# A change to a kernel

A Trainium2 kernel in raw Bass. Each change is traced through the code before it is run; then its result is given, and at the end why.

## The inputs

From the reference program:

~~~python
D_MODEL = 1024
BATCH = 1
SEQ = 256
DEPTH = 2
GMLP_GROUPS = 8
GMLP_GROUP_DIM = 64
GMLP_WIDTH = GMLP_GROUPS * GMLP_GROUP_DIM
CHUNK = 128
MLA_HEADS = 8
QK_NOPE_DIM = 64
QK_ROPE_DIM = 32
V_HEAD_DIM = 64
Q_LORA_RANK = 384
KV_LORA_RANK = 256
QK_HEAD_DIM = QK_NOPE_DIM + QK_ROPE_DIM
MLA_WIDTH = MLA_HEADS * V_HEAD_DIM
ROPE_THETA = 10000.0
Q_BLOCK = 128
IN_SPLITS = (
    GMLP_WIDTH,
    2 * GMLP_WIDTH,
    2 * GMLP_WIDTH + Q_LORA_RANK,
    2 * GMLP_WIDTH + Q_LORA_RANK + KV_LORA_RANK,
    2 * GMLP_WIDTH + Q_LORA_RANK + KV_LORA_RANK + QK_ROPE_DIM,
    2 * GMLP_WIDTH + Q_LORA_RANK + KV_LORA_RANK + QK_ROPE_DIM + D_MODEL,
)
IN_TOTAL = 2 * GMLP_WIDTH + Q_LORA_RANK + KV_LORA_RANK + QK_ROPE_DIM + 2 * D_MODEL
DENSE_FF = 2752
N_EXPERTS = 8
TOP_K = 2
EXPERT_FF = 3584
MOE_BLOCK = 128
N_DENSE = (DEPTH + 1) // 2
N_MOE = DEPTH // 2
EPS = 1e-6
kernel_name = "hybrid_gmlp_mla_moe_block"
_drawn_inputs = setup_inputs
def setup_inputs(seed: int = 0) -> dict:
    key = jax.random.key(seed)
    ks = iter(jax.random.split(key, 32))
    L, D = DEPTH, D_MODEL
    def nrm(shape, scale):
        return jax.random.normal(next(ks), shape, jnp.float32) * scale
    return {
        "x": nrm((BATCH, SEQ, D), 1.0),
        "c": nrm((BATCH, D), 1.0),
        "positions": jnp.broadcast_to(jnp.arange(SEQ, dtype=jnp.int32)[None, :], (BATCH, SEQ)),
        "ada_w": nrm((L, D, 6 * D), D ** -0.5),
        "ada_b": nrm((L, 6 * D), 0.02),
        "norm_mix_pre": 1.0 + nrm((L, D), 0.05),
        "norm_mix_post": 1.0 + nrm((L, D), 0.05),
        "norm_ffn_pre": 1.0 + nrm((L, D), 0.05),
        "norm_ffn_post": 1.0 + nrm((L, D), 0.05),
        "w_in": nrm((L, D, IN_TOTAL), D ** -0.5),
        "gmlp_ln_g": 1.0 + nrm((L, GMLP_WIDTH), 0.05),
        "gmlp_ln_b": nrm((L, GMLP_WIDTH), 0.02),
        "gmlp_ws": nrm((L, GMLP_GROUPS, CHUNK, CHUNK), CHUNK ** -0.5),
        "gmlp_bs": 1.0 + nrm((L, GMLP_GROUPS, CHUNK), 0.02),
        "mla_q_norm": 1.0 + nrm((L, Q_LORA_RANK), 0.05),
        "mla_w_uq": nrm((L, Q_LORA_RANK, MLA_HEADS * QK_HEAD_DIM), Q_LORA_RANK ** -0.5),
        "mla_kv_norm": 1.0 + nrm((L, KV_LORA_RANK), 0.05),
        "mla_w_ukv": nrm((L, KV_LORA_RANK, MLA_HEADS * (QK_NOPE_DIM + V_HEAD_DIM)), KV_LORA_RANK ** -0.5),
        "w_branch_a": nrm((L, GMLP_WIDTH, D), GMLP_WIDTH ** -0.5),
        "w_branch_b": nrm((L, MLA_WIDTH, D), MLA_WIDTH ** -0.5),
        "w_out": nrm((L, D, D), D ** -0.5),
        "ffn_w_gate": nrm((N_DENSE, D, DENSE_FF), D ** -0.5),
        "ffn_w_up": nrm((N_DENSE, D, DENSE_FF), D ** -0.5),
        "ffn_w_down": nrm((N_DENSE, DENSE_FF, D), DENSE_FF ** -0.5),
        "moe_router": nrm((N_MOE, D, N_EXPERTS), D ** -0.5),
        "moe_router_bias": nrm((N_MOE, N_EXPERTS), 0.01),
        "moe_w1": nrm((N_MOE, N_EXPERTS, D, EXPERT_FF), D ** -0.5),
        "moe_w3": nrm((N_MOE, N_EXPERTS, D, EXPERT_FF), D ** -0.5),
        "moe_w2": nrm((N_MOE, N_EXPERTS, EXPERT_FF, D), EXPERT_FF ** -0.5),
    }
def setup_inputs(seed=0):
    import zlib
    import numpy as np
    out = dict(_drawn_inputs(seed))
    spreads = {}
    factors = {'mla_q_norm': 5.888, 'gmlp_ln_b': 2.67}
    for name, (base, spread) in spreads.items():
        noise = np.random.default_rng([zlib.crc32(name.encode()), seed]).standard_normal(out[name].shape)
        drawn = base * np.exp(spread * noise) if base else spread * noise
        out[name] = __import__('jax').numpy.asarray(drawn.astype(out[name].dtype))
    for name, factor in factors.items():
        out[name] = (out[name] * factor).astype(out[name].dtype)
    return out
~~~

## The kernel

This version passes the check below. Parts that the changes do not touch are left out, as marked.

~~~python
from contextlib import ExitStack
import numpy as np
import concourse.bass as bass
from concourse import mybir
P = 128
D = 1024
SEQ = 256
T = SEQ // P
K = D // P
L = 2
GROUPS, GDIM = 8, 64
GW = GROUPS * GDIM
HEADS, NOPE, ROPE, VD = 8, 64, 32, 64
# ... lines 14 to 17 left out
HALF = ROPE // 2
THETA = 10000.0
FF_DENSE = 2752
FT = (FF_DENSE + P - 1) // P
FG = FT // 2
LASTROW = (FT * P - FF_DENSE)
EXPERTS = 8
FF_EXP = 3584
GRP = 512
NG = FF_EXP // GRP
SPARE = 3
ITEMS = EXPERTS + SPARE
CH = 2048
NRAW, NSPLIT = 7, 3
PER_ITEM = 6 * NG
# ... lines 33 to 38 stand in the diff
ALU = mybir.AluOpType
ACT = mybir.ActivationFunctionType
AX = mybir.AxisListType.X
SH_M, SC_M, G_M, SH_F, SC_F, G_F = range(6)
COL_C = 0
# ... lines 44 to 68 left out
WEIGHTS = mixer_chunks(0) + ffn_chunks() + mixer_chunks(1)
CHUNK = {name: s for s, (name, _, _, _) in enumerate(WEIGHTS)}
NW = len(WEIGHTS)
# ... lines 72 to 95 left out
def spot(kind, g, half=1, first=False):
    if kind == "w2":
        c = 6 * (g + 1) + 4 + half
    else:
        c = 6 * g + (0 if kind == "w1" else 2) + half
    return c if first and c < 4 else c - 2
# ... lines 102 to 115 left out
def build(nc, A, out):
    with ExitStack() as ctx:
        def sb(name, shape, dt=f32):
            return ctx.enter_context(nc.sbuf_tensor(name, shape, dt))
        def sem(name):
            return ctx.enter_context(nc.semaphore(name))
        raw = sb("raw", [P, NRAW, CH])
        hi = sb("hi", [P, NSPLIT, CH], f32r)
        lo = sb("lo", [P, NSPLIT, CH], f32r)
        x = sb("x_tok", [P, T, D])
        r2 = sb("r2", [P, T * D])
        r3 = sb("r3", [P, T * D])
        r4 = sb("r4", [P, 4 * 512])
        r5 = sb("r5", [P, T * HEADS * VD])
        r6 = sb("r6", [P, 2 * HEADS * SEQ])
        r7 = sb("r7", [P, D])
        gate_m = sb("gate_m", [P, D])
        acc = sb("ada_acc", [P, D])
        hTh, hTl = (sb(n, [P, K, SEQ], f32r) for n in ("hT_hi", "hT_lo"))
        bTh, bTl = (sb(n, [P, K, SEQ], f32r) for n in ("bT_hi", "bT_lo"))
        cols = sb("cols", [P, COLS])
        cact = sb("silu_c", [P, K])
        AB = sb("scale_shift", [P, 2 * L, 2, K])
        ident = sb("ident", [P, P])
        ones = sb("ones", [P, P])
        before = sb("before", [P, P])
        mask = sb("mask", [P, 2 * P])
        slots = sb("slots", [P, P])
        pos_i, posf = sb("pos_i", [P, T], i32), sb("posf", [P, T])
        inv = sb("inv_freq", [P, HALF])
        cosT, sinT = (sb(n, [P, T, HALF]) for n in ("cos", "sin"))
        ms, rstd = sb("mean_sq", [P, 4]), sb("rstd", [P, 4])
        bn, mv = sb("bn", [P, T, 6]), sb("mean_var", [P, T, 2])
        small = sb("small", [P, 4])
        warm = sb("warm", [P, 1])
        mx, nmx = sb("mx", [P, 6, 4]), sb("neg_max", [P, 6, 4])
        psum_p, rinv = sb("sum_p", [P, 6, 4]), sb("rinv", [P, T, HEADS])
        rope_t = sb("rope_t", [P, 2, T * HALF])
        lt_mask = sb("lt_mask", [P, EXPERTS, EXPERTS])
        spare_no = sb("spare_no", [P, SPARE, EXPERTS])
# ... lines 156 to 162 stand in the diff
        v_g = r2[:, 0:T * GW].rearrange("p (t d) -> p t d", t=T)
        u_g = r2[:, T * GW:2 * T * GW].rearrange("p (t d) -> p t d", t=T)
        scratch = r3[:, 0:T * D].rearrange("p (t d) -> p t d", t=T)
        hf = r3[:, 0:K * SEQ].rearrange("p (k s) -> p k s", k=K)
        NQ = T * (HEADS + 1) * QKD
        qk = r3[:, 0:NQ].rearrange("p (t h d) -> p t h d", t=T, h=HEADS + 1)
        k_tok = r4[:, 0:T * HEADS * QKD].rearrange("p (t h d) -> p t h d", t=T, h=HEADS)
        pT = r3[:, 0:4 * 512].rearrange("p (u s) -> p u s", u=4)
        lat = r4[:, 0:T * LATC * P].rearrange("p (t d) -> p t d", t=T)
        S = r4[:, :].rearrange("p (u s) -> p u s", u=4)
        v_tok = r5[:, :].rearrange("p (t d) -> p t d", t=T)
        qT = r6[0:QKD, 0:HEADS * SEQ].rearrange("p (h s) -> p h s", h=HEADS)
        kT = r6[0:QKD, HEADS * SEQ:2 * HEADS * SEQ].rearrange("p (h s) -> p h s", h=HEADS)
        ln_g, ln_b = r6[:, HEADS * SEQ:HEADS * SEQ + GW], r6[:, HEADS * SEQ + GW:HEADS * SEQ + 2 * GW]
# ... lines 177 to 186 stand in the diff
        def col(at, n=1):
            return cols[:, at:at + n]
        consts_in, small_in = sem("consts_in"), sem("small_in")
        x_in = sem("x_in")
        raw_full = [sem(f"raw_full{i}") for i in range(NRAW)]
        hi_done = sem("hi_done")
        raw_done = sem("raw_done")
        used = sem("used")
        ws_in, ln_in, post_m_in, post_f_in = (sem(n) for n in ("ws_in", "ln_in", "post_m_in", "post_f_in"))
        pool_setup, ws_masked = sem("pool_setup"), sem("ws_masked")
        cact_ready = sem("cact_ready")
        ada_acc, ada_full, ada_used = sem("ada_acc"), sem("ada_full"), sem("ada_used")
        ang_ready, rope_ready = sem("ang_ready"), sem("rope_ready")
        var_ready, rstd_ready = sem("var_ready"), sem("rstd_ready")
        sq_done, diag_ready, xt_full = (sem(n) for n in ("sq_done", "diag_ready", "xt_full"))
        hf_ready, hth_ready, ht_ready = sem("hf_ready"), sem("hth_ready"), sem("ht_ready")
        lat_copied, vu_done, lat_ready, latT_full = (sem(n) for n in ("lat_copied", "vu_done", "lat_ready", "latT_full"))
        latTh_ready, latT_ready = sem("latTh_ready"), sem("latT_ready")
        attn_copied, qk_ready = sem("attn_copied"), sem("qk_ready")
        qT_full, kT_full, qT_copied, kT_copied = (sem(n) for n in ("qT_full", "kT_full", "qT_copied", "kT_copied"))
        vn_ready, z_full, uz_ready = sem("vn_ready"), sem("z_full"), sem("uz_ready")
        sc_full, s_ready, nmx_ready, p_ready = (sem(n) for n in ("sc_full", "s_ready", "nmx_ready", "p_ready"))
        pT_full, pT_copied, o_full, o_ready = (sem(n) for n in ("pT_full", "pT_copied", "o_full", "o_ready"))
        brT_full, brTh_ready, brT_ready = sem("brT_full"), sem("brTh_ready"), sem("brT_ready")
        sig_done, mg_done, mth_ready, mt_ready = (sem(n) for n in ("sig_done", "mg_done", "mth_ready", "mt_ready"))
        y_full, x_done, sum_ready = sem("y_full"), sem("x_done"), sem("sum_ready")
        silu_done, hb_done, hbh_ready, hb_ready = (sem(n) for n in ("silu_done", "hb_done", "hbh_ready", "hb_ready"))
        router_full, ex_in, ex_done, sel_ready, count_full, pos_ready, gates_ready, route_ready = (
            sem(n) for n in ("router_full", "ex_in", "ex_done", "sel_ready", "count_full", "pos_ready", "gates_ready",
                             "route_ready"))
# ... lines 217 to 224 stand in the diff
        def _(sp):
            sp.dma_start(cols[:, :], A["cols"]).then_inc(consts_in, 16)
            for r, (kind, n, q) in enumerate(STREAM):
                if r >= NRAW:
                    sp.wait_ge(raw_done, r - NRAW + 1)
                if kind == "ada":
# ... lines 231 to 238 left out
            def item_loads(i, chunks, expert):
                for c, kind, g, half, before_ in chunks:
                    sp.wait_ge(raw_done, i * PER_ITEM + (NR + c - NRAW + 1))
                    e = expert - 1 if before_ else expert
                    src = A["moe_" + kind]
                    src = src[e, g, half] if isinstance(e, int) else \
                        src[bass.ds(e, 1), g, half, :, :].rearrange("e p n -> p (e n)")
# ... lines 246 to 252 left out
            spare = sp.value_load(info[0:1, ITEMS:ITEMS + 1], min_val=0, max_val=SPARE)
            with sp.If(spare > 0):
                with sp.Fori(EXPERTS, ITEMS) as i:
                    with sp.If(i < spare + EXPERTS):
                        expert = sp.value_load(info[0:1, bass.ds(i, 1)], min_val=0, max_val=EXPERTS - 1)
# ... lines 258 to 263 left out
        def _(pool):
# ... lines 265 to 271 left out
            def load_post(dst, name, l, s):
                pool.dma_start(dst[:, :], A[name][l:l + 1].to_broadcast([P, D])).then_inc(s, 16)
            def mask_ws(l):
                pool.wait_ge(ws_in, 16 * (l + 1))
                pool.affine_select(out=ws, in_=ws, compare_op=ALU.is_ge, fill=0.0, base=0,
                                   pattern=[[0, GROUPS], [1, P]], channel_multiplier=-1).then_inc(ws_masked, 1)
            pool.memset(warm[:, :], 1.0).then_inc(p_step, 1)
            pool.memset(ident[:, :], 0.0).then_inc(p_step, 1)
            pool.memset(ones[:, :], 1.0).then_inc(p_step, 1)
            pool.memset(before[:, :], 1.0).then_inc(p_step, 1)
            pool.memset(mask[:, :], 0.0).then_inc(p_step, 1)
            pool.memset(lt_mask[:, :, :], 1.0).then_inc(p_step, 1)
            for j in range(SPARE):
                pool.memset(spare_no[:, j, :], float(j)).then_inc(p_step, 1)
            for f in range(HALF):
                value = float(np.float32(1.0) / np.float32(THETA) ** np.float32(2.0 * f / ROPE))
# ... lines 288 to 294 stand in the diff
                               pattern=[[1, P]], channel_multiplier=-1).then_inc(pool_setup, 1)
            pool.affine_select(out=mask[:, P:2 * P], in_=mask[:, P:2 * P], compare_op=ALU.is_ge, fill=NEG, base=0,
                               pattern=[[-1, P]], channel_multiplier=1).then_inc(pool_setup, 1)
            pool.affine_select(out=lt_mask[:, :, :], in_=lt_mask[:, :, :], compare_op=ALU.is_gt, fill=0.0, base=0,
                               pattern=[[1, EXPERTS], [-1, EXPERTS]], channel_multiplier=0).then_inc(pool_setup, 1)
            pool.tensor_copy(slots[:, :], slots_i).then_inc(pool_setup, 1)
            pool.tensor_copy(eidx[:, :], eidx_i).then_inc(pool_setup, 1)
            def link(ins):
# ... lines 303 to 315 stand in the diff
                m = pool.tensor_scalar(ang[:, t, :], inv[:, :], posf[:, t:t + 1], None, ALU.mult)
            link(m)
            for dst, quarter in ((cosT, 0.25), (sinT, 0.0)):
                r, turn = (rope_t[:, z, 0:T * HALF].rearrange("p (t d) -> p t d", t=T) for z in range(2))
                link(pool.tensor_scalar(dst[:, :, :], ang[:, :, :], 1.0 / TWO_PI, quarter, ALU.mult, ALU.add))
                link(pool.tensor_scalar(dst[:, :, :], dst[:, :, :], BIG, None, ALU.add))
                link(pool.tensor_scalar(dst[:, :, :], dst[:, :, :], -BIG, None, ALU.add))
                for c, src in ((C1, ang[:, :, :]), (C2, r), (C3, r)):
                    link(pool.tensor_scalar(turn, dst[:, :, :], -c, None, ALU.mult))
                    link(pool.tensor_tensor(r, src, turn, ALU.add))
                link(pool.tensor_scalar(r, r, quarter * TWO_PI, LIMIT, ALU.add, ALU.min))
# ... lines 327 to 339 left out
            pool.wait_ge(x_done, 2 * T)
            load_ws(1)
            load_ln(1)
            mask_ws(1)
# ... lines 344 to 350 stand in the diff
            def hi_part(s):
                r = RAW_OF["w", s, 0]
                e = WEIGHTS[s][3]
                act.wait_ge(raw_full[r % NRAW], 16 * (r // NRAW + 1))
                if s >= NSPLIT:
                    act.wait_ge(used, s - NSPLIT + 1)
                act.activation(hi[:, s % NSPLIT, 0:e], raw[:, r % NRAW, 0:e], ACT.Copy).then_inc(hi_done, 1)
            def upto(name, ahead=2):
                while done[0] < min(CHUNK[name] + ahead + 1, NW):
                    hi_part(done[0])
                    done[0] += 1
            def need(name):
                act.wait_ge(used, CHUNK[name] + 1)
            def item_hi(i, lo_c, hi_c):
                for c in range(lo_c, hi_c):
                    slot, s = (NR + c) % NRAW, (NW + c) % NSPLIT
                    act.wait_ge(raw_full[slot], i * (16 * PER_ITEM // NRAW) + 16 * ((NR + c) // NRAW + 1))
                    act.wait_ge(used, i * PER_ITEM + (NW + c - NSPLIT + 1))
                    act.activation(hi[:, s, :], raw[:, slot, :], ACT.Copy).then_inc(hi_done, 1)
            roots, xs = [0], [0]
            def root(n, at=0):
                roots[0] += 1
                act.wait_ge(var_ready, roots[0])
                act.activation(rstd[:, at:at + n], ms[:, at:at + n], ACT.Sqrt).then_inc(rstd_ready, 1)
            def square(src, t, at):
                act.activation(scratch[:, t, :].rearrange("p (c s) -> p c s", c=2), src, ACT.Square, scale=D ** -0.5,
# ... lines 377 to 398 left out
            act.wait_ge(p_step, 1)
# ... lines 400 to 405 left out
            def mixer(l):
# ... lines 407 to 424 left out
                for kk in range(LATC):
                    act.wait_ge(latT_full, 3 * l + kk // 2 + 1)
                    at = COL_QN + l * QC + kk if kk < QC else COL_KVN + l * KC + kk - QC
                    act.activation(bTh[:, kk, :], ps[:, [5, 6, 0][kk // 2], (kk % 2) * SEQ:(kk % 2 + 1) * SEQ],
                                   ACT.Identity, scale=col(at)).then_inc(latTh_ready, 1)
# ... lines 430 to 493 left out
            def ffn():
                h_hi(1)
                for j in range(FG):
                    upto(f"fu{j}")
                    need(f"fu{j}")
                    for i in (2 * j, 2 * j + 1):
                        if i >= 4:
                            act.wait_ge(hb_ready, i - 3)
                        act.activation(r4[:, (i % 4) * SEQ:(i % 4 + 1) * SEQ], ps[:, i % 3, 0:SEQ], ACT.Silu).then_inc(silu_done, 1)
                    for i in (2 * j, 2 * j + 1):
                        act.wait_ge(hb_done, i + 1)
                        if i >= K:
                            act.wait_ge(used, CHUNK[f"fd{(i - K) // 2}"] + 1)
                        act.activation(bTh[:, i % K, :], r4[:, (i % 4) * SEQ:(i % 4 + 1) * SEQ], ACT.Copy).then_inc(hbh_ready, 1)
# ... lines 508 to 518 left out
            act.activation(r4[:, 1024:1024 + T * EXPERTS], r4[:, 1024:1024 + T * EXPERTS], ACT.Exp).then_inc(ex_done, 1)
            def gather_hi(i, par, h):
                act.wait_ge(m_xf, i * 2 + h + 1)
                act.activation(hTh[:, 4 * h:4 * h + 4, par * P:(par + 1) * P],
                               r3[:, 512 * h:512 * h + 512].rearrange("p (k s) -> p k s", k=4), ACT.Copy).then_inc(m_xh, 1)
            def hidden_hi(i, g):
                act.wait_ge(m_t, i * NG + g + 1)
                act.activation(bTh[:, 0:4, 0:P], ps[:, 6, :].rearrange("p (c s) -> p c s", c=4), ACT.Copy).then_inc(m_hh, 1)
# ... lines 527 to 532 stand in the diff
                        gather_hi(i, par, h)
                    if not ahead:
                        item_hi(i, 0, 2)
                at = [(3 if ahead else 2) if first else 0]
                def upto_c(c):
                    item_hi(i, at[0], c + 1)
                    at[0] = max(at[0], c + 1)
                for g in range(NG):
# ... lines 541 to 547 stand in the diff
                    if g:
# ... lines 549 to 556 stand in the diff
                        gather_hi(i + 1, 1 - par, g - (NG - 2))
# ... lines 558 to 563 stand in the diff
                item(j * 2 + 1, 1, False, True)
                item(j * 2 + 2, 0, False, True)
            item(EXPERTS - 1, 1, False, False)
            drain(EXPERTS - 1)
            act.wait_ge(route_ready, 1)
            spare = act.value_load(info[0:1, ITEMS:ITEMS + 1], min_val=0, max_val=SPARE)
# ... lines 570 to 576 left out
            for t in range(T):
                square(y_exp[:, t, :].rearrange("p (c s) -> p c s", c=2), t, t)
                root(1, t)
        @block.vector
        def _(dve):
            steps = [0]
            def link(ins):
                steps[0] += 1
                ins.then_inc(v_step, 1)
                dve.wait_ge(v_step, steps[0])
            done, sums, gates = [0], [0], [0]
            def acc_of(a):
                return r5 if a == 1 else acc
# ... lines 590 to 614 left out
            def ada_use(a, half):
# ... lines 616 to 619 left out
                if v in (G_M, G_F):
# ... lines 621 to 623 left out
                    dve.tensor_tensor(g, ps[:, 7, :], g, ALU.mult).then_inc(ada_used, 1)
# ... lines 625 to 628 left out
                dve.tensor_tensor(what, ps[:, 7, 0:K], bias, ALU.add).then_inc(ada_used, 1)
# ... lines 630 to 656 left out
            def item_lo(i, lo_c, hi_c):
                for c in range(lo_c, hi_c):
                    slot, s = (NR + c) % NRAW, (NW + c) % NSPLIT
                    dve.wait_ge(hi_done, i * PER_ITEM + (NW + c + 1))
# ... lines 661 to 668 left out
            def diagonal(t):
                dve.tensor_scalar(diag[:, t, :], ident[:, :], rstd[:, T + t:T + t + 1], None, ALU.mult).then_inc(diag_ready, 1)
# ... lines 671 to 703 left out
            def residual(n, t):
                dve.scalar_tensor_tensor(x[:, t, :], y_sb[:, t, :], rstd[:, t:t + 1], x[:, t, :], ALU.mult, ALU.add).then_inc(x_done, 1)
# ... lines 706 to 723 left out
            def mixer(l):
# ... lines 725 to 738 left out
                for kk in range(LATC):
                    dve.wait_ge(latTh_ready, LATC * l + min(kk - kk % 2 + 2, LATC))
                    at = COL_QN + l * QC + kk if kk < QC else COL_KVN + l * KC + kk - QC
                    dve.scalar_tensor_tensor(bTl[:, kk, :], ps[:, [5, 6, 0][kk // 2], (kk % 2) * SEQ:(kk % 2 + 1) * SEQ],
                                             col(at), bTh[:, kk, :].bitcast(f32), ALU.mult, ALU.subtract).then_inc(latT_ready, 1)
# ... lines 744 to 792 left out
                for u in range(6):
# ... lines 794 to 799 left out
                    dve.tensor_tensor(sv, ps[:, [2, 3, 4, 5, 6, 0][u], :].rearrange("p (h s) -> p h s", h=heads), mb, ALU.add).then_inc(s_ready, 1)
                    dve.wait_ge(s_ready, 6 * l + u + 1)
                    link(dve.reduce_max(mx[:, u, 0:heads], sv, AX))
                    dve.tensor_scalar(nmx[:, u, 0:heads], mx[:, u, 0:heads], -(QKD ** -0.5), None, ALU.mult).then_inc(nmx_ready, 1)
                upto(f"m{l}.ukv")
                for t in range(T):
# ... lines 806 to 812 left out
                    dve.tensor_tensor(o_tok[:, t, :].rearrange("p (h d) -> p h d", h=HEADS), ps[:, 2 + t, :].rearrange("p (h d) -> p h d", h=HEADS),
                                      rinv[:, t, :].unsqueeze(2).to_broadcast([P, HEADS, VD]), ALU.mult).then_inc(o_ready, 1)
# ... lines 815 to 824 left out
                for j in range(4):
# ... lines 826 to 828 left out
                    dve.wait_ge(used, CHUNK[f"m{l}.ab{j}"] + 1)
                    for m_ in range(2):
# ... lines 831 to 834 left out
                        dve.tensor_tensor(merged[:, mm, :], sg[:, 0:SEQ], sg[:, SEQ:2 * SEQ], ALU.add).then_inc(mg_done, 1)
# ... lines 836 to 840 left out
            def ffn():
                h_part(1)
                for j in range(FG):
                    upto(f"fu{j}")
                    for i in (2 * j, 2 * j + 1):
                        a = r4[:, (i % 4) * SEQ:(i % 4 + 1) * SEQ]
                        dve.wait_ge(silu_done, i + 1)
                        dve.tensor_tensor(a, a, ps[:, i % 3, SEQ:2 * SEQ], ALU.mult).then_inc(hb_done, 1)
# ... lines 849 to 894 left out
            dve.tensor_scalar(slot, slot, -1.0, None, ALU.add).then_inc(pos_ready, 1)
            dve.wait_ge(pos_ready, 1)
            def gates():
                dve.wait_ge(ex_done, 1)
                link(dve.tensor_tensor(ex, ex, sel, ALU.mult))
                link(dve.reduce_sum(small[:, T:2 * T], ex, AX))
                link(dve.reciprocal(small[:, T:2 * T], small[:, T:2 * T]))
                for t in range(T):
                    m = dve.tensor_scalar(gate_tab[:, t, 0:E], ex[:, t, :], small[:, T + t:T + t + 1], None, ALU.mult)
                m.then_inc(gates_ready, 1)
                dve.wait_ge(gates_ready, 1)
            def spares():
# ... lines 907 to 910 left out
                link(dve.tensor_tensor(ee, lt_mask[:, :, :], ov.unsqueeze(1).to_broadcast([P, E, E]), ALU.mult))
                link(dve.reduce_sum(orank, ee, AX))
                link(dve.tensor_tensor(one, spare_no[:, :, :], orank.unsqueeze(1).to_broadcast([P, SPARE, E]), ALU.is_equal))
                link(dve.tensor_tensor(one, one, ov.unsqueeze(1).to_broadcast([P, SPARE, E]), ALU.mult))
                link(dve.tensor_tensor(which, one, eidx[:, :].unsqueeze(1).to_broadcast([P, SPARE, E]), ALU.mult))
                dve.reduce_sum(info_f[:, E:ITEMS], which, AX)
                for t in range(T):
                    m = dve.scalar_tensor_tensor(w3[:, t], pos_tab[:, t, 0:E].unsqueeze(1).to_broadcast([P, SPARE, E]), 1.0 - P,
                                                 one, ALU.add, ALU.mult)
                link(m)
                link(dve.reduce_sum(pos_tab[:, :, E:ITEMS], w3, AX))
                link(dve.tensor_scalar(pos_tab[:, :, E:ITEMS], pos_tab[:, :, E:ITEMS], -1.0, None, ALU.add))
                for t in range(T):
                    m = dve.tensor_tensor(w3[:, t], gate_tab[:, t, 0:E].unsqueeze(1).to_broadcast([P, SPARE, E]), one, ALU.mult)
                link(m)
                link(dve.reduce_sum(gate_tab[:, :, E:ITEMS], w3, AX))
# ... lines 927 to 955 stand in the diff
                for kk in range(4):
                    k = 4 * h + kk
                    m = dve.tensor_scalar(r3[:, k * P:(k + 1) * P], ps[:, bank, kk * P:(kk + 1) * P],
                                          AB[:, 3, 0, k:k + 1], AB[:, 3, 1, k:k + 1], ALU.mult, ALU.add)
                m.then_inc(m_xf, 1)
            def gathered_lo(i, par, h):
                dve.wait_ge(m_xh, i * 2 + h + 1)
                at = slice(par * P, (par + 1) * P)
                dve.tensor_tensor(hTl[:, 4 * h:4 * h + 4, at], r3[:, 512 * h:512 * h + 512].rearrange("p (k s) -> p k s", k=4),
                                  hTh[:, 4 * h:4 * h + 4, at].bitcast(f32), ALU.subtract).then_inc(m_x, 1)
            def hidden(i, g, first):
                a = hs[g]
                dve.wait_ge(m_silu, i * NG + g + 1)
                dve.wait_ge(used, i * PER_ITEM + (NW + spot("w3", g, 1, first) + 1))
                dve.tensor_tensor(a, a, ps[:, 2 + g % 2, :], ALU.mult).then_inc(m_hb, 1)
            def hidden_lo(i, g):
                dve.wait_ge(m_hh, i * NG + g + 1)
                dve.tensor_tensor(bTl[:, 0:4, 0:P], ps[:, 6, :].rearrange("p (c s) -> p c s", c=4),
# ... lines 974 to 982 stand in the diff
                    if ahead:
# ... lines 984 to 995 stand in the diff
                at = [(3 if ahead else 2) if first else 0]
                def upto_c(c):
                    item_lo(i, at[0], c + 1)
                    at[0] = max(at[0], c + 1)
                for g in range(NG):
                    upto_c(spot("w1", g, 1, first) + 2)
                    if g:
# ... lines 1003 to 1019 stand in the diff
            def drain(i):
# ... lines 1021 to 1027 stand in the diff
                item(j * 2 + 1, 1, False, True)
                item(j * 2 + 2, 0, False, True)
            item(EXPERTS - 1, 1, False, False)
            drain(EXPERTS - 1)
            spare = dve.value_load(info[0:1, ITEMS:ITEMS + 1], min_val=0, max_val=SPARE)
# ... lines 1033 to 1038 left out
            post(3, [y_exp[:, t, :].rearrange("p (c s) -> p c s", c=2) for t in range(T)], gate_f, False)
        @block.tensor
        def _(pe):
            summed, gates = [0], [0]
            def three(o, wh, wl, mh, ml, first, last):
                pe.matmul(o, wh, mh, start=first, stop=False)
                pe.matmul(o, wh, ml, start=False, stop=False)
                return pe.matmul(o, wl, mh, start=False, stop=last)
            def ada_sum(a, half):
# ... lines 1048 to 1056 left out
                if v in (G_M, G_F):
                    m = pe.matmul(ps[:, 7, :], ones[:, :], acc[:, half * 512:(half + 1) * 512], start=True, stop=True)
# ... lines 1059 to 1067 left out
            def finish(name, m):
                m.then_inc(used, 1)
# ... lines 1070 to 1231 left out
            def ffn():
                h_turn(1)
                def down(j):
                    wh, wl = chunk(f"fd{j}")
                    pe.wait_ge(hb_ready, 2 * j + 2)
                    for t in range(T):
                        for half in range(2):
                            for i in (2 * j, 2 * j + 1):
                                rows = slice(LASTROW if i == FT - 1 else 0, P)
# ... lines 1241 to 1277 left out
            sel = r4[:, 1024 + T * EXPERTS:1024 + 2 * T * EXPERTS].rearrange("p (t e) -> p t e", t=T)
# ... lines 1279 to 1285 left out
            m.then_inc(count_full, 1)
            def gather(i, part, bank=7):
                for kk in range(4):
                    k = 4 * part + kk
                    for t in range(T):
# ... lines 1291 to 1296 stand in the diff
                    return hi[:, (NW + c) % NSPLIT, :], lo[:, (NW + c) % NSPLIT, :]
                def up(kind, g):
                    for half in range(2):
                        if kind == "w1" and g == 0:
                            pe.wait_ge(m_x, i * 2 + half + 1)
                        wh, wl = part(spot(kind, g, half, first))
                        for kk in range(4):
                            k = 4 * half + kk
                            w = slice(kk * GRP, (kk + 1) * GRP)
                            at = slice(par * P, (par + 1) * P)
                            m = three(ps[:, (0 if kind == "w1" else 2) + g % 2, :], hTh[:, k, at], hTl[:, k, at],
                                      wh[:, w], wl[:, w], k == 0, k == K - 1)
# ... lines 1309 to 1315 stand in the diff
                    gather(i, 0)
                    gather(i, 1, 6)
                else:
                    pe.wait_ge(m_silu, i * NG)
                for g in range(NG):
                    up("w1", g)
                    if g:
                        turn(i, g - 1)
                    elif not first:
# ... lines 1325 to 1357 stand in the diff
                    m = pe.transpose(ps[:, 6, c * P:(c + 1) * P], hs[g][:, c * P:(c + 1) * P], ident[:, :])
                m.then_inc(m_t, 1)
            def down(i, g, c0):
                pe.wait_ge(m_h, i * NG + g + 1)
                for half in range(2):
                    n = c0 + half
                    pe.wait_ge(raw_done, i * PER_ITEM + (NR + n + 1))
                    wh, wl = hi[:, (NW + n) % NSPLIT, :], lo[:, (NW + n) % NSPLIT, :]
                    for cc in range(2):
                        c = 2 * half + cc
                        for q in range(2):
                            w = slice(cc * D + q * 512, cc * D + (q + 1) * 512)
                            m = three(ps[:, 4 + q, :], bTh[:, c, 0:P], bTl[:, c, 0:P], wh[:, w], wl[:, w],
                                      g == 0 and c == 0, g == NG - 1 and c == 3)
# ... lines 1372 to 1378 stand in the diff
            def drain(i):
# ... lines 1380 to 1386 stand in the diff
            with pe.Fori(0, EXPERTS // 2 - 1) as j:
                item(j * 2 + 1, 1, False, True)
                item(j * 2 + 2, 0, False, True)
            item(EXPERTS - 1, 1, False, False)
            drain(EXPERTS - 1)
            spare = pe.value_load(info[0:1, ITEMS:ITEMS + 1], min_val=0, max_val=SPARE)
# ... lines 1393 to 1397 left out
OUT_SHAPE = (1, SEQ, D)
# ... lines 1399 to 1408 left out
def lay_out(i):
    w_in = i["w_in"]
    u, v, cq, kr, ga, gb = np.split(w_in, np.cumsum([GW, GW, QR, KVR + ROPE, D]), axis=-1)
# ... lines 1412 to 1417 left out
    w_ada = i["ada_w"].reshape(L, 4, 2, P, 6, D).transpose(0, 4, 1, 3, 2, 5).reshape(L, 6, 4, P, CH)
# ... lines 1419 to 1451 left out
~~~

## The check

Each version is built for the chip and then run in the instruction-level simulator with its race detector on. The run must end, and the outputs must be finite and agree with the reference within bounds. A version can fail by a data race, a semaphore race, a deadlock, NaN or inf, wrong values, a read of memory that it has not written, or a refusal by the build. The simulator fills memory that was never written with NaN and refuses most reads of bytes that still belong to an earlier tile.

## Change 1, to the kernel above

~~~diff
--- before.py
+++ after.py
@@ -33,6 +33,7 @@
 EPS = 1e-6
 NEG = -1.0e30
 LAG_SUM, LAG_USE = 3, 6
+SETUP = 10 + SPARE + HALF
 f32 = mybir.dt.float32
 f32r = mybir.dt.float32r
 i32 = mybir.dt.int32
@@ -156,7 +157,14 @@
         rb = sb("router_bias", [P, EXPERTS])
         eidx = sb("expert_idx", [P, EXPERTS])
         pos_tab, gate_tab = (sb(n, [P, T, ITEMS]) for n in ("pos_tab", "gate_tab"))
-        pg = sb("pg", [P, 2, T])
+        pg = sb("pg", [P, T])
+        vals = sb("slot_vals", [P, T, 4])
+        held = sb("slot_held", [P, 2, 4])
+        dump, ndump = sb("dump_row", [P, 1]), sb("neg_dump_row", [P, 1])
+        gidx, sidx = sb("gather_row", [P, 1], i32), sb("scatter_row", [P, 2], i32)
+        srow = sb("scatter_row_f", [P, 1])
+        rows_x = nc.dram_tensor("rows_x", [SEQ, D], f32, kind="Internal").ap()
+        rows_y = nc.dram_tensor("rows_y", [SEQ + P, D], f32, kind="Internal").ap()
         info = sb("info", [P, ITEMS + 1], i32)
         ps = ctx.enter_context(nc.psum_tensor("ps", [P, 8, 512], f32))
         y_sb = r2[:, :].rearrange("p (t d) -> p t d", t=T)
@@ -177,10 +185,13 @@
         o_tok = r6[:, 0:T * GW].rearrange("p (t d) -> p t d", t=T)
         merged = r6[:, HEADS * SEQ:2 * HEADS * SEQ].rearrange("p (k s) -> p k s", k=K)
         y_exp = r6[:, 0:T * D].rearrange("p (t d) -> p t d", t=T)
+        xn = r6[:, T * D:2 * T * D].rearrange("p (t d) -> p t d", t=T)
+        x_rows = acc
         ws = r7[:, :].rearrange("p (g t) -> p g t", g=GROUPS)
         gate_f = r7
         diag = r4[:, 4 * 512 - T * P:].rearrange("p (t s) -> p t s", t=T)
         slots_i, eidx_i = r4[:, 0:P].bitcast(i32), r4[:, P:P + EXPERTS].bitcast(i32)
+        tok_i = r4[:, P + EXPERTS:P + EXPERTS + T].bitcast(i32)
         ang = r4[:, 2 * P:2 * P + T * HALF].rearrange("p (t d) -> p t d", t=T)
         hs = [(r2 if g == NG - 1 else r3)[:, at:at + GRP] for g in range(NG)
               for at in [0 if g == NG - 1 else 1024 + GRP * (g % 2)]]
@@ -217,8 +228,11 @@
         m_pos, m_gath, m_xf, m_xh, m_x = (sem(n) for n in ("m_pos", "m_gath", "m_xf", "m_xh", "m_x"))
         m_gt, m_gtc, m_silu, m_hb, m_t, m_hh, m_h = (sem(n) for n in ("m_gt", "m_gtc", "m_silu", "m_hb", "m_t", "m_hh", "m_h"))
         m_yc, m_sc, m_acc = sem("m_yc"), sem("m_sc"), sem("m_acc")
+        xn_ready, xn_out, y_zero = sem("xn_ready"), sem("xn_out"), sem("y_zero")
+        first_hot, idx_full, idx_ready = sem("first_hot"), sem("idx_full"), sem("idx_ready")
+        rows_in, rows_out, y_in = sem("rows_in"), sem("rows_out"), sem("y_in")
         out_done = sem("out_done")
-        v_step, v_loop = sem("v_step"), sem("v_loop")
+        v_step, v_loop, v_rows = sem("v_step"), sem("v_loop"), sem("v_rows")
         p_step = sem("p_step")
         block = ctx.enter_context(nc.Block())
         @block.sync
@@ -288,7 +302,9 @@
                 pool.memset(inv[:, f:f + 1], value).then_inc(p_step, 1)
             pool.iota(slots_i, pattern=[[1, P]], base=0, channel_multiplier=0).then_inc(p_step, 1)
             pool.iota(eidx_i, pattern=[[1, EXPERTS]], base=0, channel_multiplier=0).then_inc(p_step, 1)
-            pool.wait_ge(p_step, 8 + SPARE + HALF)
+            pool.iota(tok_i, pattern=[[P, T]], base=0, channel_multiplier=1).then_inc(p_step, 1)
+            pool.memset(vals[:, :, :], 1.0).then_inc(p_step, 1)
+            pool.wait_ge(p_step, SETUP)
             pool.affine_select(out=ident[:, :], in_=ident[:, :], compare_op=ALU.not_equal, fill=1.0, base=0,
                                pattern=[[-1, P]], channel_multiplier=1).then_inc(pool_setup, 1)
             pool.affine_select(out=before[:, :], in_=before[:, :], compare_op=ALU.is_gt, fill=0.0, base=0,
@@ -303,13 +319,16 @@
                 steps[0] += 1
                 ins.then_inc(p_step, 1)
                 pool.wait_ge(p_step, steps[0])
-            steps = [8 + SPARE + HALF]
+            steps = [SETUP]
             TWO_PI = 2.0 * np.pi
             C1 = 6.28125
             C2 = float(np.round((TWO_PI - C1) * 2 ** 20) / 2 ** 20)
             C3 = float(TWO_PI - C1 - C2)
             BIG = 1.5 * 2.0 ** 23
             LIMIT = float(np.nextafter(np.float32(np.pi), np.float32(0)))
+            pool.tensor_copy(vals[:, :, 0], tok_i)
+            pool.tensor_scalar(dump[:, :], tok_i[:, 0:1], float(SEQ), None, ALU.add)
+            pool.tensor_scalar(ndump[:, :], tok_i[:, 0:1], -1.0, -float(SEQ), ALU.mult, ALU.add)
             pool.wait_ge(small_in, 32)
             link(pool.tensor_copy(posf[:, :], pos_i[:, :]))
             for t in range(T):
@@ -344,7 +363,23 @@
             pool.wait_ge(z_full, 2 * T)
             load_post(gate_f, "post_f", 1, post_f_in)
             pool.wait_ge(mt_ready, 2 * T)
-            pool.memset(r6[:, 0:T * D], 0.0).then_inc(m_acc, 1)
+            pool.memset(r6[:, 0:T * D], 0.0).then_inc(y_zero, 1)
+            pool.wait_ge(y_zero, 1)
+            pool.dma_start(rows_y[0:SEQ].rearrange("(t p) d -> p t d", p=P), y_exp).then_inc(rows_out, 16)
+            pool.wait_ge(xn_ready, 1)
+            pool.dma_start(rows_x.rearrange("(t p) d -> p t d", p=P), xn).then_inc(xn_out, 16)
+            pool.wait_ge(xn_out, 16)
+            for i in range(EXPERTS):
+                if i + 1 < EXPERTS:
+                    pool.wait_ge(idx_ready, i + 2)
+                    pool.indirect_dma_start(out=x_rows[:, :], out_offset=None, in_=rows_x,
+                                            in_offset=bass.IndirectOffsetOnAxis(ap=gidx[:, 0:1], axis=0)).then_inc(rows_in, 16)
+                    pool.wait_ge(rows_out, 16 * (i + 1))
+                    pool.wait_ge(m_yc, i + 1)
+                    pool.indirect_dma_start(out=rows_y, out_offset=bass.IndirectOffsetOnAxis(ap=sidx[:, i % 2:i % 2 + 1], axis=0),
+                                            in_=r5[:, :], in_offset=None, compute_op=ALU.add).then_inc(rows_out, 16)
+            pool.wait_ge(rows_out, 16 * EXPERTS)
+            pool.dma_start(y_exp, rows_y[0:SEQ].rearrange("(t p) d -> p t d", p=P)).then_inc(y_in, 16)
         @block.scalar
         def _(act):
             done = [0]
@@ -527,6 +562,11 @@
             def copy_y(i, last):
                 act.wait_ge(used, i * PER_ITEM + (NW + last + 1))
                 act.activation(r5[:, :].rearrange("p (c s) -> p c s", c=2), ps[:, 4:6, :], ACT.Copy).then_inc(m_yc, 1)
+            def weighted_y(i, par, last):
+                act.wait_ge(used, i * PER_ITEM + (NW + last + 1))
+                act.wait_ge(rows_out, (i + 1) * 16)
+                act.activation(r5[:, :].rearrange("p (c s) -> p c s", c=2), ps[:, 4:6, :], ACT.Identity,
+                               scale=held[:, par, 2:3]).then_inc(m_yc, 1)
             def item(i, par, first, ahead):
                 if first:
                     for h in range(2):
@@ -541,7 +581,7 @@
                     c = spot("w1", g, 1, first)
                     if g == 1 and not first:
                         upto_c(c + 1)
-                        copy_y(i - 1, spot("w2", NG - 1))
+                        weighted_y(i - 1, 1 - par, spot("w2", NG - 1))
                     upto_c(min(c + 2, PER_ITEM - 1))
                     act.wait_ge(used, i * PER_ITEM + (NW + c + 1))
                     act.activation(hs[g], ps[:, g % 2, :], ACT.Silu).then_inc(m_silu, 1)
@@ -549,8 +589,8 @@
                         hidden_hi(i, g - 1)
                     elif not first:
                         hidden_hi(i - 1, NG - 1)
-                    if g == 3:
-                        act.wait_ge(m_gt, i + 1)
+                    if g == 3 and not ahead:
+                        act.wait_ge(m_gt, i - (EXPERTS - 2))
                         act.activation(r4[:, 512:512 + SEQ], ps[:, 7, 0:SEQ], ACT.Copy).then_inc(m_gtc, 1)
                     if ahead and g >= NG - 2:
                         upto_c(min(c + 3, PER_ITEM - 1))
@@ -558,6 +598,8 @@
                 upto_c(PER_ITEM - 1)
             def drain(i):
                 hidden_hi(i, NG - 1)
+                if isinstance(i, int):
+                    act.wait_ge(rows_out, 16 * (i + 1))
                 copy_y(i, PER_ITEM - 1)
             item(0, 0, True, True)
             with act.Fori(0, EXPERTS // 2 - 1) as j:
@@ -927,29 +969,36 @@
                 dve.tensor_copy(info[:, :], info_f).then_inc(route_ready, 1)
                 dve.wait_ge(route_ready, 1)
             def one_hot(t, value):
-                return dve.tensor_scalar(r4[:, t * P:(t + 1) * P], slots[:, :], pg[:, 0, t:t + 1], value, ALU.is_equal, ALU.mult)
+                return dve.tensor_scalar(r4[:, t * P:(t + 1) * P], slots[:, :], pg[:, t:t + 1], value, ALU.is_equal, ALU.mult)
             def gate_hot(t):
-                return dve.tensor_scalar(r4[:, 256 + t * P:256 + (t + 1) * P], slots[:, :], pg[:, 0, t:t + 1], pg[:, 1, t:t + 1],
+                return dve.tensor_scalar(r4[:, 256 + t * P:256 + (t + 1) * P], slots[:, :], pg[:, t:t + 1], vals[:, t, 2:3],
                                          ALU.is_equal, ALU.mult)
-            def select(i):
-                dve.tensor_copy(pg[:, 0, :], pos_tab[:, :, bass.ds(i, 1)].rearrange("p t o -> p (t o)"))
-                dve.tensor_copy(pg[:, 1, :], gate_tab[:, :, bass.ds(i, 1)].rearrange("p t o -> p (t o)")).then_inc(v_loop, 1)
+            def select(i, by_row):
+                dve.tensor_copy(pg[:, :], pos_tab[:, :, bass.ds(i, 1)].rearrange("p t o -> p (t o)"))
+                dve.tensor_copy(vals[:, :, 2], gate_tab[:, :, bass.ds(i, 1)].rearrange("p t o -> p (t o)")).then_inc(v_loop, 1)
                 dve.wait_ge(v_loop, i + 1)
                 for t in range(T):
-                    one_hot(t, rstd[:, T + t:T + t + 1])
+                    one_hot(t, 1.0 if by_row else rstd[:, T + t:T + t + 1])
                     m = gate_hot(t)
                 m.then_inc(m_pos, 1)
             def select_first():
-                link(dve.tensor_copy(pg[:, 0, :], pos_tab[:, :, 0]))
+                link(dve.tensor_copy(pg[:, :], pos_tab[:, :, 0]))
                 for t in range(T):
                     m = one_hot(t, rstd[:, T + t:T + t + 1])
                 m.then_inc(m_pos, 1)
                 gates()
-                dve.tensor_copy(pg[:, 1, :], gate_tab[:, :, 0]).then_inc(v_loop, 1)
+                dve.tensor_copy(vals[:, :, 2], gate_tab[:, :, 0]).then_inc(v_loop, 1)
                 dve.wait_ge(v_loop, 1)
-                for t in range(T):
-                    m = gate_hot(t)
-                m.then_inc(gates_ready, 1)
+            def rows(i, par, later=True):
+                dve.wait_ge(idx_full, i + 1)
+                if later:
+                    dve.wait_ge(rows_out, i * 16)
+                dve.tensor_copy(gidx[:, :], ps[:, 7, 0:1])
+                dve.tensor_copy(held[:, par, :], ps[:, 7, 0:4]).then_inc(v_rows, 1)
+                dve.wait_ge(v_rows, 2 * i + 1)
+                dve.scalar_tensor_tensor(srow[:, :], held[:, par, 1:2], ndump[:, :], held[:, par, 0:1], ALU.mult, ALU.add).then_inc(v_rows, 1)
+                dve.wait_ge(v_rows, 2 * i + 2)
+                dve.tensor_scalar(sidx[:, par:par + 1], srow[:, :], dump[:, :], None, ALU.add).then_inc(idx_ready, 1)
             def gathered(i, h, first):
                 dve.wait_ge(m_gath, i * 2 + h + 1)
                 bank = 6 if first and h else 7
@@ -974,9 +1023,11 @@
                                   bTh[:, 0:4, 0:P].bitcast(f32), ALU.subtract).then_inc(m_h, 1)
             def add_y(i, q, bank=7):
                 ya = y_exp[:, q // 2, (q % 2) * 512:(q % 2 + 1) * 512]
-                if q == 0:
-                    dve.wait_ge(m_acc, i * 4 + 1)
-                dve.wait_ge(m_sc, i * 4 + q + 1)
+                if q == 0 and isinstance(i, int):
+                    dve.wait_ge(y_in, 16)
+                elif q == 0:
+                    dve.wait_ge(m_acc, (i - (EXPERTS - 1)) * 4)
+                dve.wait_ge(m_sc, (i - (EXPERTS - 1)) * 4 + q + 1)
                 dve.tensor_tensor(ya, ya, ps[:, bank, :], ALU.add).then_inc(m_acc, 1)
             def item(i, par, first, ahead):
                 if first:
@@ -984,12 +1035,18 @@
                         select_first()
                         item_lo(0, 2, 3)
                     else:
-                        dve.wait_ge(m_gt, i)
-                        select(i)
+                        dve.wait_ge(m_gt, i - (EXPERTS - 1))
+                        select(i, False)
                     for h in range(2):
                         gathered(i, h, True)
                         gathered_lo(i, par, h)
                     if ahead:
+                        for t in range(T):
+                            m = one_hot(t, 1.0)
+                        m.then_inc(first_hot, 1)
+                        for t in range(T):
+                            m = dve.tensor_scalar(xn[:, t, :], x[:, t, :], rstd[:, T + t:T + t + 1], None, ALU.mult)
+                        m.then_inc(xn_ready, 1)
                         spares()
                     else:
                         item_lo(i, 0, 2)
@@ -1003,17 +1060,16 @@
                         hidden_lo(i, g - 1)
                     elif not first:
                         hidden_lo(i - 1, NG - 1)
-                    if not first and g in (1, 2):
-                        add_y(i - 1, 2 * g - 2)
-                    if ahead and g == 4:
-                        dve.wait_ge(m_gt, i + 1)
-                        select(i + 1)
+                    if ahead and g == 2:
+                        select(i + 1, True)
                     if ahead and g >= NG - 2:
                         gathered(i + 1, g - (NG - 2), False)
                     upto_c(spot("w3", g, 1, first) + 2)
                     hidden(i, g, first)
-                    if not first and g in (1, 2):
-                        add_y(i - 1, 2 * g - 1)
+                    if first and ahead and g == 1:
+                        rows(i, par, False)
+                    if ahead and g == 3:
+                        rows(i + 1, 1 - par)
                     if ahead and g >= NG - 2:
                         gathered_lo(i + 1, 1 - par, g - (NG - 2))
                 upto_c(PER_ITEM - 1)
@@ -1021,7 +1077,7 @@
                 hidden_lo(i, NG - 1)
                 for q in range(4):
                     add_y(i, q, DRAIN[q])
-                dve.wait_ge(m_acc, i * 4 + 5)
+                dve.wait_ge(m_acc, (i - (EXPERTS - 1)) * 4 + 4)
                 dve.memset(small[:, 0:1], 0.0)
             item(0, 0, True, True)
             with dve.Fori(0, EXPERTS // 2 - 1) as j:
@@ -1291,6 +1347,15 @@
                         m = pe.matmul(ps[:, bank, kk * P:(kk + 1) * P], x[:, t, k * P:(k + 1) * P], r4[:, t * P:(t + 1) * P],
                                       start=(t == 0), stop=(t == T - 1))
                 m.then_inc(m_gath, 1)
+            def slot_rows():
+                for t in range(T):
+                    m = pe.matmul(ps[:, 7, 0:4], r4[:, t * P:(t + 1) * P], vals[:, t, :], start=(t == 0), stop=(t == T - 1))
+                m.then_inc(idx_full, 1)
+            def turn_rows(part):
+                for kk in range(4):
+                    k = 4 * part + kk
+                    m = pe.transpose(ps[:, 7, kk * P:(kk + 1) * P], x_rows[:, k * P:(k + 1) * P], ident[:, :])
+                m.then_inc(m_gath, 1)
             def item(i, par, first, ahead):
                 def part(c):
                     pe.wait_ge(raw_done, i * PER_ITEM + (NR + c + 1))
@@ -1309,7 +1374,8 @@
                         m.then_inc(used, 1)
                 if first:
                     pe.wait_ge(m_pos, i + 1)
-                    pe.wait_ge(m_acc, i * 4 + 1)
+                    if not ahead:
+                        pe.wait_ge(m_acc, (i - (EXPERTS - 1)) * 4)
                     if ahead:
                         pe.wait_ge(pos_ready, 1)
                         pe.wait_ge(ht_ready, 16)
@@ -1325,33 +1391,30 @@
                         turn(i - 1, NG - 1)
                     if g == 1 and not first:
                         pe.wait_ge(m_yc, i)
-                        scatter(i - 1, 0)
-                    if g == 3:
-                        pe.wait_ge(m_acc, i * 4 + 1)
-                        if first and ahead:
-                            pe.wait_ge(m_xf, i * 2 + 1)
-                            pe.wait_ge(gates_ready, 2)
+                    if first and ahead and g == 1:
+                        pe.wait_ge(first_hot, 1)
+                        slot_rows()
+                    if ahead and g == 3:
+                        pe.wait_ge(m_pos, i + 2)
+                        pe.wait_ge(idx_ready, i + 1)
+                        slot_rows()
+                    if not ahead and g == 3:
                         for t in range(T):
                             m = pe.transpose(ps[:, 7, t * P:(t + 1) * P], r4[:, 256 + t * P:256 + (t + 1) * P], ident[:, :])
                         m.then_inc(m_gt, 1)
                     if ahead and g == NG - 2:
-                        pe.wait_ge(m_gtc, i + 1)
-                        pe.wait_ge(m_pos, i + 2)
-                        gather(i + 1, 0)
+                        pe.wait_ge(rows_in, i * 16 + 16)
+                        turn_rows(0)
                     if ahead and g == NG - 1:
                         pe.wait_ge(m_xf, i * 2 + 3)
-                        gather(i + 1, 1)
+                        turn_rows(1)
                     if first and ahead and g == 0:
                         pe.wait_ge(route_ready, 1)
                     up("w3", g)
-                    if g in (1, 2) and not first:
-                        scatter(i - 1, 2 * g - 1)
                     if g:
                         down(i, g - 1, spot("w2", g - 1, 0))
                     elif not first:
                         down(i - 1, NG - 1, spot("w2", NG - 1, 0))
-                    if g == 1 and not first:
-                        scatter(i - 1, 2)
             def turn(i, g):
                 pe.wait_ge(m_hb, i * NG + g + 1)
                 for c in range(4):
@@ -1372,7 +1435,7 @@
                     m.then_inc(used, 1)
             def scatter(i, q, bank=7):
                 if q and bank == 7:
-                    pe.wait_ge(m_acc, i * 4 + 1 + q)
+                    pe.wait_ge(m_acc, (i - (EXPERTS - 1)) * 4 + q)
                 m = pe.matmul(ps[:, bank, :], r4[:, 512 + (q // 2) * P:512 + (q // 2 + 1) * P], r5[:, (q % 2) * 512:(q % 2 + 1) * 512],
                               start=True, stop=True)
                 m.then_inc(m_sc, 1)
@@ -1380,7 +1443,7 @@
                 turn(i, NG - 1)
                 down(i, NG - 1, PER_ITEM - 2)
                 pe.wait_ge(m_yc, i + 1)
-                pe.wait_ge(m_gtc, i + 1)
+                pe.wait_ge(m_gtc, i - (EXPERTS - 2))
                 for q in range(4):
                     scatter(i, q, DRAIN[q])
             item(0, 0, True, True)
~~~

### Trace

1. Hunks in order.
- `SETUP = 10 + SPARE + HALF`: the `p_step` base.
- New SBUF `vals`, `held`, `dump`, `ndump`, `gidx`, `sidx`, `srow`; `pg` loses a plane; DRAM `rows_x` [256,1024] and `rows_y` [384,1024].
- Views: `xn` = r6[2048:4096], `x_rows` = `acc`, `tok_i` = r4[136:138].
- Ten new semaphores.
- Pool: iota, memset, three setup operations; `y_zero` replaces its `m_acc` increment; DRAM writes, 7 gathers, 7 accumulating scatters, and a read-back under `y_in`.
- Scalar: `weighted_y`; `m_gt` only when `not ahead`; `drain` waits on `rows_out`.
- Vector: `select(i, by_row)`, `rows`, `xn`, rebased `add_y`.
- Tensor: `slot_rows`, `turn_rows` in bank 7; in-loop scatters removed; rebased `m_acc`, `m_gtc`.

2. Setup count. Six named memsets, SPARE, HALF, three iotas and the `vals` memset give 10 + SPARE + HALF. This equals `SETUP`, and `steps = [SETUP]` starts from it. `vals` holds token id, 1, gate, 1. `dump` is p+256 and `ndump` is -p-256. Does anything overwrite `tok_i` before Pool reads it? `ang` starts at r4[256], clear of 136:138. `lat` covers both, and the reads of `tok_i` precede those of `ang` on Pool. The wait before the first `lat` write is left out.

3. Index arithmetic. `slot_rows` multiplies one-hot [token, slot] by `vals[:, t, :]`, so bank 7 columns 0:4 hold token, occupancy, gate, occupancy. An occupied slot gives tok + (-p-256) + (p+256) = tok. An empty slot gives p+256. Scatter indices are 0..255 or 256..383, unique within one DMA, which is what the Trainium skill's DMA page requires of indirect scatters. All fit the 384 rows. Gather indices of empty slots are 0; a repeated source row is harmless.

4. Item 0. `select_first` scales the one-hot by rstd and `gathered` waits for both `m_gath` counts, so the second `one_hot(t, 1.0)` does not overwrite a live operand. `first_hot` then opens `slot_rows` at g=1, after the vector engine has emptied bank 7. `rows(0, 0, False)` waits `idx_full` 1 and ends with `idx_ready` 1. Between them runs `spares()`, whose scratch addresses are left out, so whether they meet r4[0:256] cannot be settled.

5. Item 0 continued. `select(1, True)` at g=2 follows `rows(0)`, so `vals` and r4 are free. It brings `v_loop` to 2 and `m_pos` to 2. PE at g=3 waits `m_pos` 2 and `idx_ready` 1, then raises `idx_full` to 2. `rows(1, 1)` waits that and `rows_out` 16, the zero write. Pool's gather then waits `idx_ready` 2. At g=5 PE waits `rows_in` 16, which also places `turn_rows(0)` after the vector read of bank 7. `turn_rows(1)` waits `m_xf` 3. No cycle.

6. Middle trip, i=3, par=1. `weighted_y(2, 0, ...)` waits `rows_out` 48: zero write plus scatters 0 and 1, so r5 is free. It brings `m_yc` to 3 and scatter 2 starts. `rows(4, 0)` overwrites `held[:, 0]` and `sidx[:, 0:1]`, which weighted_y(2) and scatter 2 read. Its wait is `rows_out` 64, zero write plus scatters 0..2, so both are finished. `gidx` was last read by the gather for item 3, whose completion PE awaited in item 2 and the vector engine saw through `m_gath`. Could scatter 2 wait on `rows(4)`? No: Pool iteration 2 needs `idx_ready` 4, from `rows(3)` in item 2.

7. `acc` reuse. The gather for item 5 waits `idx_ready` 6, raised in item 4 at g=3. PE's last read of the previous rows was in item 3 at g=6, and the vector engine waited on its `m_gath`. The ADA order against the first gather is in left-out lines, but vector program order separates its own `acc` work from `idx_ready` 2.

8. Removed `m_acc` waits. In ahead items bank 7 is serialised by `m_x`, `idx_ready`, `rows_in` and `m_xf` instead. PE still waits `m_yc` i before reusing banks 4 and 5.

9. Last trip. In item 7 no index is built. `weighted_y(6)` brings `m_yc` to 7, Pool issues scatter 6, and `rows_out` reaches 16 + 7·16 = 128. That satisfies `rows_out, 16 * EXPERTS` and ACT's drain wait. Pool reads `rows_y[0:SEQ]` into `y_exp`; `add_y(7, 0)` waits `y_in` 16. Transposes raise `m_gt` to 1, ACT `m_gtc` to 1, scatters `m_sc` to 4, additions `m_acc` to 4, and drain waits exactly 4. For spare i=8, `m_gt` 1, `m_acc` 4, `m_pos` 9 and `m_gath` 17 all agree.

10. r6. The zero DMA reads columns 0:2048 while `xn` writes 2048:4096, so they are disjoint. `merged` was read before `mt_ready`. `xn_ready` precedes the DRAM write and `xn_out` 16 precedes the gathers. Ordering of `rows_x` closes.

11. `rows_y`. Who writes rows 256..383 before they are read? The only initial write is `pool.dma_start(rows_y[0:SEQ]..., y_exp)`, rows 0..255. The first scatter has `compute_op=ALU.add`. The Trainium skill's DMA page says an accumulate reads its destination and writes it later. A slot p left empty goes to row p+256. About 512 assignments over 8 experts average 64 of 128 slots, so empty slots occur in practice on every run. Scatter 0 therefore reads dump rows that nothing has written.

12. Does a zero contribution help? Empty slots have gate 0, so r5 adds 0, but NaN + 0 is NaN. These rows never return: the read-back takes `rows_y[0:SEQ]`. The final output would therefore stay finite; the exposure is the unwritten read itself and a NaN on the way.

13. Small checks. `weighted_y` uses a [P,1] SBUF scale, a legal ScalarE operand. PSUM is read only by vector and scalar engines. Gather and accumulate are on the Pool queue, where the Trainium skill puts indirect and accumulating DMAs. SBUF growth is under 1 KiB, and the total cannot be formed because `COLS` is left out.

14. Weighing. Semaphore counts, slot parity, bank 7 and the final drain close on the printed lines. The one fault found is the accumulating read of dump rows 256..383, met at scatter 0 on every schedule. The check names a read of unwritten memory as a failure, though the data is discarded, and a simulator that does not inspect an accumulate's DRAM destination would let it through. The forecast is a read of never-written memory, with substantial doubt.

Verdict before the run: it reads memory that it has not written, or goes out of bounds (chance of passing: 47 in 100).

### Result

The version passed the check. It also gave the right result on a Trainium2 chip.

## Why change 1 passed

A near version failed with a data race:

~~~text
RaceCondition: Single-core race (core 0)
WRITE(scatter_row) without proper synchronization with prior op READ(scatter_row) that updates rows_out to 16, but this WRITE only waited on rows_out >= 0.
Prior Instruction I-1047 :  PL DMACopy out=[dt.float32@rows_y_set:[[1024, 384], [1, 1024]]] in=[dt.float32@r5_set:[[1024, 128], [1, 1024]], dt.int32@scatter_row_set:[[2, 128], [1, 1]], R[Pool_last_index_1045]] queue=qPoolDynamic mode=Copy oob_is_err=True cce_op=AluOpType.add single_packet=False ant_dge_precooked=False  update:S[rows_out]+=16
[cut]
~~~

From that version to this one (the hunks that bear on the fault; 3 others are left out):

~~~diff
--- before.py
+++ after.py
@@ -366,5 +366,5 @@
             pool.memset(r6[:, 0:T * D], 0.0).then_inc(y_zero, 1)
             pool.wait_ge(y_zero, 1)
-            pool.dma_start(rows_y[0:SEQ].rearrange("(t p) d -> p t d", p=P), y_exp).then_inc(y_in, 16)
+            pool.dma_start(rows_y[0:SEQ].rearrange("(t p) d -> p t d", p=P), y_exp).then_inc(rows_out, 16)
             pool.wait_ge(xn_ready, 1)
             pool.dma_start(rows_x.rearrange("(t p) d -> p t d", p=P), xn).then_inc(xn_out, 16)
@@ -375,12 +375,9 @@
                     pool.indirect_dma_start(out=x_rows[:, :], out_offset=None, in_=rows_x,
                                             in_offset=bass.IndirectOffsetOnAxis(ap=gidx[:, 0:1], axis=0)).then_inc(rows_in, 16)
-                    if i == 0:
-                        pool.wait_ge(y_in, 16)
-                    else:
-                        pool.wait_ge(rows_out, 16 * i)
+                    pool.wait_ge(rows_out, 16 * (i + 1))
                     pool.wait_ge(m_yc, i + 1)
                     pool.indirect_dma_start(out=rows_y, out_offset=bass.IndirectOffsetOnAxis(ap=sidx[:, i % 2:i % 2 + 1], axis=0),
                                             in_=r5[:, :], in_offset=None, compute_op=ALU.add).then_inc(rows_out, 16)
-            pool.wait_ge(rows_out, 16 * (EXPERTS - 1))
+            pool.wait_ge(rows_out, 16 * EXPERTS)
             pool.dma_start(y_exp, rows_y[0:SEQ].rearrange("(t p) d -> p t d", p=P)).then_inc(y_in, 16)
         @block.scalar
@@ -993,6 +990,8 @@
                 dve.tensor_copy(vals[:, :, 2], gate_tab[:, :, 0]).then_inc(v_loop, 1)
                 dve.wait_ge(v_loop, 1)
-            def rows(i, par):
+            def rows(i, par, later=True):
                 dve.wait_ge(idx_full, i + 1)
+                if later:
+                    dve.wait_ge(rows_out, i * 16)
                 dve.tensor_copy(gidx[:, :], ps[:, 7, 0:1])
                 dve.tensor_copy(held[:, par, :], ps[:, 7, 0:4]).then_inc(v_rows, 1)
@@ -1069,5 +1068,5 @@
                     hidden(i, g, first)
                     if first and ahead and g == 1:
-                        rows(i, par)
+                        rows(i, par, False)
                     if ahead and g == 3:
                         rows(i + 1, 1 - par)
~~~

The easiest place to break is the two-column `sidx`. `rows(i, par)` rewrites column `i % 2`, which scatter i-2 reads as its row list. The scatter is a DMA, so nothing in vector-engine order holds the rewrite back. The line that does is `dve.wait_ge(rows_out, i * 16)`. The zero write supplies the first 16 of `rows_out` and every scatter 16 more, so `rows(2, 0)` waits for 32: zero write plus scatter 0. `rows(4, 0)` waits for 64, through scatter 2.

The near version lacked that wait. There the zero write counted on `y_in`, so scatter 0 itself brought `rows_out` to 16. The message names the accumulating copy from `r5` reading `scatter_row`, I-1047, and a write that had waited only for `rows_out >= 0`. The writer is not named; it is likely `rows(2, 0)`, the first to reuse column 0. `rows(0, 0)` and `rows(1, 1)` precede scatter 0 through `idx_ready`, so `later=False` on the first call is safe.

The rule comes from the message, and the Trainium skill's DMA page agrees: of the counts on a DMA's semaphore, only the full completion count orders that DMA with later work.

The trace in hindsight. Steps 11 and 14 went wrong. "Scatter 0 therefore reads dump rows that nothing has written" was turned into a failure by assuming that the check inspects the destination an accumulate reads in DRAM. The run passed, so that read did not fail it; whether those bytes held NaN or were simply not inspected, no run shows. The printed code already showed that no result depends on them: `rows_y[0:SEQ]` is all that is read back, empty slots go to rows 256 to 383, and gathers use `rows_x`. Step 12 said this and step 14 overrode it. The passing version still has those unwritten dump rows, and its result on the chip was right.

Step 11 also overclaims for scatter 0. At most 512 assignments fall in items 0 to 6, which have 896 slots, so at least 384 of those are empty, but not necessarily in item 0.

Step 6 was right and found the deciding wait: 64 before `rows(4, 0)`. Step 14 should have named it as the riskiest access.

To carry over. When a DMA reads its row indices from a small rotating buffer, check that the engine refilling a column waits for the completion count of the scatter that last used it, counting every other DMA on that semaphore. For an accumulate onto unwritten padding rows of a float32 DRAM tensor, such as `rows_y` here, check whether any later read-back or gather reaches those rows before ranking it as a failure.
